# A change to a kernel

A Trainium2 kernel in Tile. Each change is traced through the code before it is run; then its result is given, and at the end why.

## The inputs

From the reference program:

~~~python
D_MODEL = 1024
BATCH = 1
SEQ = 1024
DEPTH = 1
D_MIX = D_MODEL
D_A = D_MIX // 2
D_B = D_MIX - D_A
N_HEADS_A = 4
HEAD_DIM_A = D_A // N_HEADS_A
CHUNK = 128
N_GROUPS_B = 4
GROUP_DIM_B = D_B // N_GROUPS_B
D_IN = 3 * D_A + 2 * D_B
EPS = 1e-6
kernel_name = "hybrid_gmlp_fnet_encoder_layer"
_first_inputs = setup_inputs
_narrow_inputs = setup_inputs
_drawn_inputs = setup_inputs
def setup_inputs(seed: int = 0) -> dict:
    key = jax.random.key(seed)
    ks = jax.random.split(key, 16)
    f32 = jnp.float32
    x = jax.random.normal(ks[0], (BATCH, SEQ, D_MODEL), f32)
    pre_g = 1.0 + 0.02 * jax.random.normal(ks[1], (DEPTH, D_MODEL), f32)
    post_g = 1.0 + 0.02 * jax.random.normal(ks[2], (DEPTH, D_MODEL), f32)
    w_in = jax.random.normal(ks[3], (DEPTH, D_MODEL, D_IN), f32) * D_MODEL ** -0.5
    ln_g = 1.0 + 0.02 * jax.random.normal(ks[4], (DEPTH, D_A), f32)
    ln_b = 0.02 * jax.random.normal(ks[5], (DEPTH, D_A), f32)
    w_s = jax.random.normal(ks[6], (DEPTH, N_HEADS_A, CHUNK, CHUNK), f32) * CHUNK ** -0.5
    b_s = 0.02 * jax.random.normal(ks[7], (DEPTH, N_HEADS_A, CHUNK), f32)
    w_f = jax.random.normal(ks[8], (DEPTH, N_GROUPS_B, GROUP_DIM_B, GROUP_DIM_B), f32) * GROUP_DIM_B ** -0.5
    b_f = 0.02 * jax.random.normal(ks[9], (DEPTH, N_GROUPS_B, GROUP_DIM_B), f32)
    w_out = jax.random.normal(ks[10], (DEPTH, D_MIX, D_MODEL), f32) * D_MIX ** -0.5
    return {"x": x, "pre_g": pre_g, "post_g": post_g, "w_in": w_in,
            "ln_g": ln_g, "ln_b": ln_b, "w_s": w_s, "b_s": b_s,
            "w_f": w_f, "b_f": b_f, "w_out": w_out}
def setup_inputs(seed=0):
    import zlib
    import numpy as np
    out = dict(_first_inputs(seed))
    spreads = {}
    factors = {}
    for name, (base, spread) in spreads.items():
        noise = np.random.default_rng([zlib.crc32(name.encode()), seed]).standard_normal(out[name].shape)
        drawn = base * np.exp(spread * noise) if base else spread * noise
        out[name] = __import__('jax').numpy.asarray(drawn.astype(out[name].dtype))
    for name, factor in factors.items():
        out[name] = (out[name] * factor).astype(out[name].dtype)
    return out
def setup_inputs(seed=0):
    out = dict(_narrow_inputs(seed))
    wider = {'post_g': 4.42, 'ln_g': 7.21, 'ln_b': 6.11, 'b_s': 6.78, 'b_f': 4.28}
    for name, times in wider.items():
        mean = out[name].mean()
        out[name] = (mean + times * (out[name] - mean)).astype(out[name].dtype)
    return out
def setup_inputs(seed=0):
    import zlib
    import numpy as np
    out = dict(_drawn_inputs(seed))
    spreads = {}
    factors = {}
    for name, (base, spread) in spreads.items():
        noise = np.random.default_rng([zlib.crc32(name.encode()), seed]).standard_normal(out[name].shape)
        drawn = base * np.exp(spread * noise) if base else spread * noise
        out[name] = __import__('jax').numpy.asarray(drawn.astype(out[name].dtype))
    for name, factor in factors.items():
        out[name] = (out[name] * factor).astype(out[name].dtype)
    return out
~~~

## The kernel

This version passes the check below.

~~~python
from contextlib import ExitStack
import concourse.bass as bass
import concourse.tile as tile
from concourse import mybir
from concourse.masks import make_identity
from concourse._compat import with_exitstack
F32 = mybir.dt.float32
F32R = mybir.dt.float32r
AF = mybir.ActivationFunctionType
ALU = mybir.AluOpType
PE = mybir.EngineType.PE
P = 128
S = 1024
D = 1024
KT = D // P
EPS = 1e-6
WARM = 8
RSQRT2 = 0.7071067811865476
@with_exitstack
def encoder_layer_kernel(
    ctx: ExitStack,
    tc: tile.TileContext,
    x0: bass.AP,
    xT: bass.AP,
    x: bass.AP,
    w_nat: bass.AP,
    w_fea: bass.AP,
    w_out: bass.AP,
    w_sT: bass.AP,
    w_f: bass.AP,
    b_s: bass.AP,
    post_g: bass.AP,
    dft: bass.AP,
    out: bass.AP,
):
    nc = tc.nc
    big = ctx.enter_context(tc.tile_pool(name="big", bufs=1))
    con = ctx.enter_context(tc.tile_pool(name="con", bufs=1))
    sm = ctx.enter_context(tc.tile_pool(name="sm", bufs=4))
    ps = ctx.enter_context(tc.tile_pool(name="ps", bufs=8, space=bass.MemoryType.PSUM))
    NS = 35
    def slot(name, shape=(P, 1024), dt=F32):
        return big.tile(list(shape), dt, tag="S", name=name, bufs=NS)
    def tmp(name, shape=(P, 1024), dt=F32):
        return big.tile(list(shape), dt, tag="tmp", name=name, bufs=6)
    def raw_slot(name):
        return big.tile([P, 1024], F32, tag="raw", name=name, bufs=4)
    def bank(name):
        return ps.tile([P, 512], F32, tag="ps", name=name)
    def split(src, hi, lo, hi_on_act=True):
        if hi_on_act:
            nc.scalar.copy(hi, src)
        else:
            nc.vector.tensor_copy(hi, src)
        nc.vector.tensor_tensor(lo, src, hi.bitcast(F32), op=ALU.subtract)
    def mm3(o, lh, ll, rh, rl, start, stop):
        nc.tensor.matmul(o, lh, rh, start=start, stop=False)
        nc.tensor.matmul(o, lh, rl, start=False, stop=False)
        nc.tensor.matmul(o, ll, rh, start=False, stop=stop)
    head = big.tile([P, 20 + S], F32, tag="raw", name="head", bufs=4)
    wv0 = raw_slot("wv0")
    nc.sync.dma_start(head[:, 0:276], x0[:, 0:276])
    nc.sync.dma_start(wv0[:, 0:512], w_nat[1, 0])
    nc.sync.dma_start(head[:, 276:1044], x0[:, 276:1044])
    vec_sb = con.tile([P, 20], F32, name="vec_sb")
    nc.vector.tensor_copy(vec_sb, head[:, 0:20])
    pre_g, ln_g, b_f, ln_b = (vec_sb[:, a:b] for a, b in ((0, 8), (8, 12), (12, 16), (16, 20)))
    ones = con.tile([P, P], F32, name="ones")
    nc.vector.memset(ones, 1.0)
    ones_r = con.tile([P, P], F32R, name="ones_r")
    nc.scalar.copy(ones_r, ones)
    expo = con.tile([P, 8], F32, name="expo")
    nc.gpsimd.memset(expo, -0.5)
    eps = con.tile([P, 1], F32, name="eps")
    nc.gpsimd.memset(eps, EPS)
    ident = con.tile([P, P], F32, name="ident")
    make_identity(nc, ident)
    def rsqrt(dst, src):
        nc.gpsimd.tensor_tensor(dst, src, expo[:, 0:src.shape[1]], op=ALU.pow)
    pe_order = tc.manual_schedule(engines={PE})
    ctx.enter_context(pe_order)
    warm = bank("warm")
    for i in range(WARM):
        nc.tensor.matmul(warm[:, 0:P], ones, ones, start=True, stop=True)
    halves = [slice(0, 512), slice(512, 1024)]
    hh, hl, wv = [], [], []
    sq = tmp("sq")
    xs = {}
    def square(kt):
        if kt == 0:
            nc.scalar.activation(sq, xs[kt], AF.Square)
        else:
            sq1 = tmp(f"sq{kt}")
            nc.scalar.activation(sq1, xs[kt], AF.Square)
            nc.vector.tensor_tensor(sq, sq, sq1, op=ALU.add)
    for kt in range(KT):
        if kt == 0:
            xr, pg = head[:, 20:1044], head[:, 0:1]
        else:
            xr = raw_slot(f"xr{kt}")
            nc.sync.dma_start(xr, xT[kt - 1])
            pg = pre_g[:, kt:kt + 1]
        if kt % 2 == 0:
            wr = wv0 if kt == 0 else raw_slot(f"wv{kt}")
            wv.append((slot(f"wvh{kt}", (P, 2, 512), F32R), slot(f"wvl{kt}", (P, 2, 512), F32R)))
        wrv = wr.rearrange("p (k n) -> p k n", k=2)[:, kt % 2]
        wh, wl = (t[:, kt % 2] for t in wv[-1])
        if kt > 0:
            nc.sync.dma_start(wrv, w_nat[1, kt])
        h = slot(f"hh{kt}", dt=F32R)
        l = slot(f"hl{kt}", dt=F32R)
        hh.append(h)
        hl.append(l)
        if kt == 0:
            split(wrv, wh, wl, hi_on_act=False)
        for sl in ([slice(0, 256), slice(256, 640), slice(640, 1024)] if kt == 0 else [slice(0, 1024)]):
            nc.scalar.activation(h[:, sl], xr[:, sl], AF.Copy, scale=pg)
            nc.vector.scalar_tensor_tensor(l[:, sl], xr[:, sl], pg, h[:, sl].bitcast(F32), op0=ALU.mult, op1=ALU.subtract)
        if kt > 0:
            split(wrv, wh, wl)
        if kt > 0:
            square(kt - 1)
        xs[kt] = xr
    square(KT - 1)
    sqh = tmp("sqh", dt=F32R)
    sql = tmp("sql", dt=F32R)
    split(sq, sqh, sql)
    def chunk(t, c):
        return t[:, c * P:(c + 1) * P]
    def row_sum(o, hi, lo, sl):
        nc.tensor.matmul(o, ones_r, hi[:, sl], start=True, stop=False)
        nc.tensor.matmul(o, ones_r, lo[:, sl], start=False, stop=True)
    rcol = con.tile([P, 8], F32, name="rcol")
    msq = con.tile([P, 8], F32, name="msq")
    R = con.tile([P, S], F32, name="R")
    Rq = [sm.tile([P, 512], F32, tag="t", name=f"Rq{i}", bufs=4) for i in range(2)]
    def stat_rows(i):
        prow = bank(f"prow{i}")
        row_sum(prow, sqh, sql, halves[i])
        nc.scalar.copy(Rq[i], prow)
    def diagonal(o, t, scale):
        nc.vector.scalar_tensor_tensor(sm.tile([P, P], F32, name="junk", bufs=2), t, scale, ident, op0=ALU.mult, op1=ALU.mult, accum_out=o)
    def stat_finish():
        for i in range(8):
            diagonal(msq[:, i:i + 1], chunk(Rq[i // 4], i % 4), 1.0 / D)
        nc.vector.tensor_scalar_add(msq, msq, EPS)
        rsqrt(rcol, msq)
    def rstd_row():
        for i, sl in enumerate(halves):
            r = R[:, sl]
            nc.scalar.activation(r, Rq[i], AF.Sqrt, bias=eps, scale=1.0 / D)
            nc.vector.reciprocal(r, r)
            t = sm.tile([P, 512], F32, tag="t", name=f"newton{i}", bufs=4)
            nc.vector.tensor_tensor(t, r, r, op=ALU.mult)
            nc.vector.scalar_tensor_tensor(t, Rq[i], D * EPS, t, op0=ALU.add, op1=ALU.mult)
            nc.vector.tensor_scalar(t, t, -0.5 / D, 1.5, op0=ALU.mult, op1=ALU.add)
            nc.vector.tensor_tensor(r, r, t, op=ALU.mult)
    v = []
    def v_finish(c, pv):
        if c % 2 == 0:
            v.append(slot(f"v{c}", (P, 2, 512)))
        vt = v[-1][:, c % 2]
        nc.scalar.activation(vt, pv, AF.Gelu, scale=rcol[:, c:c + 1])
        st = sm.tile([P, 6], F32, name="st")
        nc.vector.bn_stats(st, vt)
        mv = sm.tile([P, 2], F32, name="mv")
        nc.vector.bn_aggr(mv, st)
        ve = sm.tile([P, 1], F32, name="ve")
        nc.vector.tensor_scalar_add(ve, mv[:, 1:2], EPS)
        rs = sm.tile([P, 1], F32, name="rs")
        rsqrt(rs, ve)
        nc.vector.tensor_scalar(vt, vt, mv[:, 0:1], rs, op0=ALU.subtract, op1=ALU.mult)
    def v_step(pv, c, kt):
        wh, wl = (t[:, kt % 2] for t in wv[kt // 2])
        mm3(pv, chunk(hh[kt], c), chunk(hl[kt], c), wh, wl, kt == 0, kt == KT - 1)
    wz = []
    acc = con.tile([P, 260], F32, name="acc")
    h512 = con.tile([P, KT], F32, name="h512")
    def wz_load(i):
        wr = raw_slot(f"wz{i}")
        wrv = wr.rearrange("p (k n) -> p k n", k=2)
        nc.sync.dma_start(wrv, w_nat[0, 2 * i:2 * i + 2].rearrange("k p n -> p k n"))
        fw = tmp(f"fw{i}", (P, 2, 512))
        w4 = wrv.rearrange("p k (g c) -> p k g c", g=4)
        e4 = fw[:, :, 0:260].rearrange("p k (g c) -> p k g c", g=4)
        o4 = fw[:, :, 260:512].rearrange("p k (g c) -> p k g c", g=4)
        a, b = w4[:, :, :, 1:64], w4[:, :, :, 127:64:-1]
        nc.vector.tensor_tensor(e4[:, :, :, 1:64], a, b, op=ALU.add)
        nc.vector.tensor_tensor(o4, a, b, op=ALU.subtract)
        nc.vector.tensor_copy(e4[:, :, :, 0:65:64], w4[:, :, :, 0:65:64])
        for k in range(2):
            kt = 2 * i + k
            h5 = h512[:, kt:kt + 1]
            nc.vector.tensor_tensor(h5, hh[kt].bitcast(F32)[:, 512:513], hl[kt].bitcast(F32)[:, 512:513], op=ALU.add)
            if kt == 0:
                nc.vector.tensor_scalar_mul(acc, fw[:, k, 0:260], h5)
            else:
                nc.vector.scalar_tensor_tensor(acc, fw[:, k, 0:260], h5, acc, op0=ALU.mult, op1=ALU.add)
        t = slot(f"wzh{i}", (P, 2, 512), F32R), slot(f"wzl{i}", (P, 2, 512), F32R)
        split(fw, *t)
        wz.append(t)
    ws_sb = con.tile([P, 512], F32, name="ws_sb")
    Tb = con.tile([P, 512], F32, name="Tb")
    cs_sb = con.tile([P, 129], F32, name="cs_sb")
    wf_sb = con.tile([P, 512], F32, name="wf_sb")
    def const_load():
        nc.sync.dma_start(ws_sb, w_sT)
        nc.sync.dma_start(Tb, b_s.broadcast_to([P, 512]))
        nc.sync.dma_start(cs_sb, dft[:, 780:909])
        nc.sync.dma_start(wf_sb, w_f)
    def feature_load(f):
        wr = raw_slot(f"wf{f}r")
        nc.sync.dma_start(wr, w_fea[f])
        wh = slot(f"wf{f}h", dt=F32R)
        wl = slot(f"wf{f}l", dt=F32R)
        split(wr, wh, wl)
        return wh, wl
    pvs = [bank(f"pv{c}") for c in range(7)]
    for cs in (range(2), range(2, 5), range(5, 7)):
        for term in range(3):
            for c in cs:
                nc.tensor.matmul(pvs[c], chunk((hl if term == 2 else hh)[0], c), wv[0][term == 1][:, 0], start=term == 0, stop=False)
    for kt in range(1, KT):
        for c in range(7):
            v_step(pvs[c], c, kt)
            if kt == KT - 1:
                v_finish(c, pvs[c])
            if (kt, c) in ((5, 6), (6, 2)):
                stat_rows(kt - 5)
        if kt == 6:
            stat_finish()
            rstd_row()
            wq = [feature_load(0)]
            wz_load(0)
            const_load()
            wz_load(1)
    pv = bank("pv7")
    for kt in range(KT):
        v_step(pv, 7, kt)
    v_finish(7, pv)
    pz = []
    folds = {}
    def z_fold(kt):
        hs = tmp(f"hs{kt}")
        nc.vector.tensor_tensor(hs, hh[kt].bitcast(F32), hl[kt].bitcast(F32), op=ALU.add)
        nc.vector.tensor_tensor(hs, hs, R, op=ALU.mult)
        sd = tmp(f"sd{kt}", (P, 2, 4, P))
        hv = hs.rearrange("p (b a) -> p a b", a=8)
        for i, op in enumerate((ALU.add, ALU.subtract)):
            nc.vector.tensor_tensor(sd[:, i, 1:4], hv[:, 1:4], hv[:, 7:4:-1, ::-1], op=op)
            nc.vector.tensor_tensor(sd[:, i, 0, 1:P], hs[:, 4:512:4], hs[:, 1020:512:-4], op=op)
            nc.vector.tensor_copy(sd[:, i, 0, 0:1], hs[:, 0:1])
        folds[kt] = tmp(f"fh{kt}", (P, 2, 4, P), F32R), tmp(f"fl{kt}", (P, 2, 4, P), F32R)
        split(sd, *folds[kt])
    def z_step(kt):
        if kt == 0:
            pz.extend(bank(f"pz{t}") for t in range(4))
        fh, fl = folds[kt]
        wh, wl = (t[:, kt % 2] for t in wz[kt // 2])
        for t in range(4):
            for i, cs in enumerate((slice(0, 260), slice(260, 512))):
                for j, (l, r) in enumerate(((fh, wh), (fh, wl), (fl, wh))):
                    nc.tensor.matmul(pz[t][:, cs], l[:, i, t], r[:, cs], start=kt == 0 and i == 0 and j == 0, stop=kt == KT - 1 and i == 1 and j == 2, skip_group_check=True)
    z = []
    def z_evac():
        nc.vector.tensor_scalar_mul(acc, acc, R[:, 512:513])
        for t in range(4):
            if t % 2 == 0:
                z.append(slot(f"z{t}", (P, 2, 4, P)))
            zt = z[-1][:, t % 2]
            nc.scalar.copy(zt[:, :, 0:65], pz[t][:, 0:260].rearrange("p (g c) -> p g c", g=4))
            nc.scalar.copy(zt[:, :, 65:P], pz[t][:, 260:512].rearrange("p (g c) -> p g c", g=4))
    Z = []
    def dft_group(g):
        H = tmp(f"H{g}", (P, 10, 65))
        T = tmp(f"T{g}", (P, 10, 65))
        Zm = tmp(f"Zm{g}", (P, 8, 65))
        pa, pb = bank(f"pa{g}"), bank(f"pb{g}")
        def mm(o, lhsT, c0, c1, first, last):
            nc.tensor.matmul(o, lhsT, dft_sb[:, c0:c1], start=first, stop=last, skip_group_check=True)
        mm(pa[:, 0:260], z[0][:, 0, g], 0, 260, True, False)
        mm(pa[0:65, 0:260].rearrange("p (m r k) -> p m r k", m=2, r=2)[:, :, 0], acc[:, g * 65:g * 65 + 65], 650, 780, False, False)
        mm(pa[:, 260:390], z[1][:, 0, g], 390, 520, False, True)
        mm(pb[:, 0:130], z[0][:, 1, g], 260, 390, True, False)
        mm(pb[:, 130:260], z[1][:, 1, g], 520, 650, False, True)
        nc.scalar.copy(H[:, 0:6], pa[:, 0:390].rearrange("p (a k) -> p a k", a=6))
        nc.scalar.copy(H[:, 6:10], pb[:, 0:260].rearrange("p (a k) -> p a k", a=4))
        def tt(o, a, b, op):
            nc.vector.tensor_tensor(o, a, b, op=op)
        def stt(o, n, c, e):
            nc.vector.scalar_tensor_tensor(o, n, c, e, op0=ALU.mult, op1=ALU.add)
        tt(T[:, 0:2], H[:, 6:8], H[:, 8:10], ALU.add)
        tt(T[:, 2:4], H[:, 6:8], H[:, 8:10], ALU.subtract)
        h, t, q = H[64:P], T[64:P], Zm[64:P]
        tt(t[:, 4:6], h[:, 1:4:2], h[:, 5:3:-1], ALU.add)
        tt(t[:, 6:8], h[:, 1:4:2], h[:, 5:3:-1], ALU.subtract)
        tt(t[:, 8], t[:, 3], t[:, 0], ALU.add)
        tt(t[:, 9], t[:, 3], t[:, 0], ALU.subtract)
        tt(q[:, 0:7:6], t[:, 4:8:2], t[:, 1:3], ALU.add)
        tt(q[:, 4:1:-2], t[:, 4:8:2], t[:, 1:3], ALU.subtract)
        stt(q[:, 7:0:-6], t[:, 8:10], RSQRT2, t[:, 5:8:2])
        stt(q[:, 3:6:2], t[:, 8:10], -RSQRT2, t[:, 5:8:2])
        h, t, q = H[0:65], T[0:65], Zm[0:65]
        tt(t[:, 4:6], h[:, 0:3:2], h[:, 4:6], ALU.add)
        tt(t[:, 6:8], h[:, 0:3:2], h[:, 4:6], ALU.subtract)
        tt(t[:, 8], t[:, 1], t[:, 2], ALU.add)
        tt(t[:, 9], t[:, 1], t[:, 2], ALU.subtract)
        tt(q[:, 0:3:2], t[:, 4:8:2], t[:, 0:4:3], ALU.add)
        tt(q[:, 4:7:2], t[:, 4:8:2], t[:, 0:4:3], ALU.subtract)
        stt(q[:, 1:4:2], t[:, 8:10], RSQRT2, t[:, 5:8:2])
        stt(q[:, 5:8:2], t[:, 8:10], -RSQRT2, t[:, 5:8:2])
        zs = slot(f"Z{g}", (P, 2, 8, 65), F32R)
        split(Zm, zs[:, 0], zs[:, 1])
        Z.append(zs)
    cw = {}
    def channel_split():
        wfs = slot("wfs", (P, 2, 512), F32R)
        css = slot("css", (P, 2, P), F32R)
        split(wf_sb, wfs[:, 0], wfs[:, 1])
        split(cs_sb[:, 0:P], css[:, 0], css[:, 1])
        cw["w"], cw["c"] = wfs, css
    def channel_dft():
        ch = slot("cwh", (P, 2, 512), F32R)
        cl = slot("cwl", (P, 2, 512), F32R)
        pc = bank("pc")
        mm3(pc, cw["c"][:, 0], cw["c"][:, 1], cw["w"][:, 0], cw["w"][:, 1], True, True)
        split(pc, ch[:, 0], cl[:, 0])
        for t in (ch, cl):
            nc.vector.tensor_scalar_mul(t[:, 1], t[:, 0].bitcast(F32), cs_sb[:, 128:129])
        cw["m"] = ch, cl
    def gate_bias():
        pt = bank("pt")
        row_sum(pt, wss[:, 0], wss[:, 1], slice(0, 512))
        for hd in range(4):
            sl = slice(hd * P, (hd + 1) * P)
            nc.vector.scalar_tensor_tensor(Tb[:, sl], pt[:, sl], ln_b[:, hd:hd + 1], Tb[:, sl], op0=ALU.mult, op1=ALU.add)
    wss = slot("wss", (P, 2, 512), F32R)
    split(ws_sb, wss[:, 0], wss[:, 1])
    wz_load(2)
    wq.append(feature_load(1))
    wz_load(3)
    def feature_tile(f, epilogue, between=None):
        wh, wl = wq[f]
        for half, sl in enumerate(halves):
            pf = bank(f"pf{f}{half}")
            for kt in range(KT):
                ks = slice(kt * P, (kt + 1) * P)
                mm3(pf, wh[:, ks], wl[:, ks], hh[kt][:, sl], hl[kt][:, sl], kt == 0, kt == KT - 1)
            if between and half == 0:
                between()
            epilogue(half, sl, pf)
            after(2 * f + half)
        if f + 2 < 12:
            wq.append(feature_load(f + 2))
    Bf = []
    def fourier_group(g):
        Bg = tmp(f"B{g}", (P, 8, P))
        Bf.append(Bg)
        gs = slice(g * P, (g + 1) * P)
        ch, cl = cw["m"]
        for half in range(2):
            ks = slice(half * 4, half * 4 + 4)
            po = [bank(f"po{g}{half}{i}") for i in range(2)]
            for i in range(2):
                mm3(po[i][:, 0:260], ch[:, i, gs], cl[:, i, gs], Z[g][:, 0, ks], Z[g][:, 1, ks], True, True)
            p0, p1 = (p[:, 0:260].rearrange("p (k n) -> p k n", k=4) for p in po)
            nc.scalar.activation(Bg[:, ks, 0:65], p0, AF.Identity, bias=b_f[:, g:g + 1])
            lo = 4 - half * 4
            rev = Bg[:, lo:lo + 4, 127:64:-1][:, ::-1, :]
            nc.vector.tensor_scalar_add(rev, p1[:, :, 1:64], b_f[:, g:g + 1])
    A = {}
    def gate_head(hd, first):
        if first:
            gate_bias()
        A[hd] = slot(f"A{hd}")
        hs = slice(hd * P, (hd + 1) * P)
        tb = Tb[:, hs].unsqueeze(1).broadcast_to([P, 4, P])
        for half, sl in enumerate(halves):
            pg = bank(f"pg{hd}{half}")
            for i in range(4):
                c = half * 4 + i
                nc.tensor.matmul(pg[:, i * P:(i + 1) * P], v[c // 2][:, c % 2, hs], ws_sb[:, hs], start=i == 0, stop=i == 3, skip_group_check=True)
            nc.vector.scalar_tensor_tensor(A[hd][:, sl].rearrange("p (c n) -> p c n", c=4), pg.rearrange("p (c n) -> p c n", c=4), ln_g[:, hd:hd + 1], tb, op0=ALU.mult, op1=ALU.add)
    mh, ml = [], []
    def scaled(pf, sl, func):
        t = sm.tile([P, 512], F32, tag="t", name="t", bufs=4)
        nc.vector.tensor_tensor(t, pf, R[:, sl], op=ALU.mult)
        nc.scalar.activation(t, t, func)
        return t
    def u_epilogue(f):
        def run(half, sl, pf):
            t = scaled(pf, sl, AF.Gelu)
            nc.vector.tensor_tensor(A[f][:, sl], A[f][:, sl], t, op=ALU.mult)
        return run
    def g_epilogue(f, src):
        m0 = slot(f"mh{f}", dt=F32R)
        m1 = slot(f"ml{f}", dt=F32R)
        mh.append(m0)
        ml.append(m1)
        def run(half, sl, pf):
            t = scaled(pf, sl, AF.Silu)
            nc.vector.tensor_tensor(t, t, src[:, sl], op=ALU.mult)
            split(t, m0[:, sl], m1[:, sl])
        return run
    z_at = {2: 0, 3: 1, 5: 2, 6: 3, 8: 4, 9: 5, 11: 6, 12: 7}
    dft_sb = slot("dft_sb", (P, 780))
    def after(i):
        if i in z_at:
            z_step(z_at[i])
            if z_at[i] < 6:
                z_fold(z_at[i] + 2)
        if i == 9:
            channel_split()
        if i == 12:
            channel_dft()
            z_evac()
        if 13 <= i <= 16:
            dft_group(i - 13)
        if 14 <= i <= 17:
            fourier_group(i - 14)
    nc.sync.dma_start(dft_sb, dft[:, 0:780])
    for kt in range(2):
        z_fold(kt)
    for f in range(4):
        feature_tile(f, u_epilogue(f), lambda: gate_head(f, f == 0))
    for f in range(4, 8):
        feature_tile(f, g_epilogue(f - 4, A[f - 4]))
    woh, wol = [[], []], [[], []]
    def out_load(half, i):
        wr = raw_slot(f"wo{half}{i}")
        wrv = wr.rearrange("p (k n) -> p k n", k=2)
        nc.sync.dma_start(wrv, w_out[2 * i:2 * i + 2, :, half * 512:(half + 1) * 512].rearrange("k p n -> p k n"))
        wh = slot(f"wo{half}{i}h", (P, 2, 512), F32R)
        wl = slot(f"wo{half}{i}l", (P, 2, 512), F32R)
        split(wrv, wh, wl)
        woh[half].append(wh)
        wol[half].append(wl)
    for f in range(8, 12):
        feature_tile(f, g_epilogue(f - 4, Bf[f - 8].rearrange("p k n -> p (k n)")))
        out_load(0, f - 8)
    for i in range(4):
        out_load(1, i)
    pg_sb = tmp("pg_sb")
    nc.sync.dma_start(pg_sb, post_g.broadcast_to([P, D]))
    nc.vector.tensor_scalar_mul(pg_sb, pg_sb, float(D) ** 0.5)
    x_t = x.rearrange("(c p) d -> c p d", c=8)
    out_t = out.rearrange("(c p) d -> c p d", c=8)
    xin, yt, ssq = {}, {}, {}
    def x_load(i):
        xin[i] = raw_slot(f"x{i}")
        nc.sync.dma_start(xin[i], x_t[i])
    def y_part(i, j, lo, hi):
        w = hi - lo
        half, a = lo // 512, lo % 512
        py = bank(f"py{i}{j}")[:, 0:w]
        ss = slice(i * P, (i + 1) * P)
        for e in range(8):
            mm3(py, mh[e][:, ss], ml[e][:, ss], woh[half][e // 2][:, e % 2, a:a + w], wol[half][e // 2][:, e % 2, a:a + w], e == 0, e == 7)
        if j == 0:
            ssq[i] = sm.tile([P, 4], F32, name="ssq")
            yt[i] = tmp(f"y{i}")
        jk = sm.tile([P, 512], F32, tag="t", name="jk", bufs=4)
        nc.scalar.activation(jk[:, 0:w], py, AF.Square, accum_out=ssq[i][:, j:j + 1])
        return py
    def y_scale(i, py, lo, hi):
        nc.vector.tensor_tensor(yt[i][:, lo:hi], py, pg_sb[:, lo:hi], op=ALU.mult)
    def y_tile(i, parts, outs):
        n = len(parts)
        part = sm.tile([P, 1], F32, name="part")
        rs = sm.tile([P, 1], F32, name="rsy")
        for j, (lo, hi) in enumerate(parts):
            py = y_part(i, j, lo, hi)
            if j < n - 1:
                y_scale(i, py, lo, hi)
                prev = D * EPS if j == 0 else part
                nc.vector.tensor_scalar_add(part, ssq[i][:, j:j + 1], prev)
            yield
        nc.vector.tensor_tensor(part, ssq[i][:, n - 1:n], part, op=ALU.add)
        rsqrt(rs, part)
        y_scale(i, py, lo, hi)
        for lo, hi in outs:
            nc.vector.scalar_tensor_tensor(yt[i][:, lo:hi], yt[i][:, lo:hi], rs, xin[i][:, lo:hi], op0=ALU.mult, op1=ALU.add)
            nc.sync.dma_start(out_t[i][:, lo:hi], yt[i][:, lo:hi])
        yield
    parts = [(0, 512), (512, 1024)]
    for i in range(3):
        x_load(i)
    first = [y_tile(i, parts, [(0, D)]) for i in range(2)]
    for _ in range(3):
        for g in first:
            next(g)
    for i in range(2, 8):
        if i > 2:
            x_load(i)
        last = i == 7
        for _ in y_tile(i, [(0, 512), (512, 768), (768, 1024)] if last else parts, parts if last else [(0, D)]):
            pass
def _dft_consts():
    import numpy as np
    r, k2, c = np.arange(128), np.arange(65), np.arange(128)
    def cis(s):
        a = 2 * np.pi * ((s[:, None] * k2[None, :]) % 1024) / 1024
        return np.stack([np.cos(a), -np.sin(a)], axis=1)
    u = cis(4 * r)
    sign = np.where(r % 2 == 0, 1.0, -1.0)[:, None, None]
    m = [u, sign * u, cis(1 + 8 * r), cis(2 + 8 * r), cis(3 + 8 * r)]
    alt = np.broadcast_to(np.where(k2 % 2 == 0, 1.0, -1.0), (128, 2, 65))
    b = 2 * np.pi * ((c[:, None] * np.where(r <= 64, r, r - 64)[None, :]) % 128) / 128
    n = 1.0 / np.sqrt(1024.0 * 128.0)
    cs = n * np.where(r <= 64, np.cos(b), np.sin(b))
    parts = [t.reshape(128, 130) for t in m + [alt]] + [cs, np.where(r <= 64, 1.0, -1.0)[:, None]]
    return np.concatenate(parts, axis=1).astype(np.float32)
def kernel(**inputs):
    import numpy as np
    import concourse.bacc as _bacc
    from concourse.bass_utils import run_bass_kernel_spmd as _run
    a = {k: np.asarray(v) for k, v in inputs.items()}
    x = a["x"][0]
    w = a["w_in"][0]
    u, v, ga, z, gb = (w[:, i * 512:(i + 1) * 512] for i in range(5))
    fea = np.concatenate([u, ga, gb], axis=1).reshape(8, 128, 12, 128).transpose(2, 1, 0, 3).reshape(12, 128, 1024)
    arrays = {
        "x0": np.concatenate([a["pre_g"].reshape(8, 128).T, a["ln_g"].reshape(4, 128).T, a["b_f"].reshape(4, 128).T, a["ln_b"].reshape(4, 128).T, x.T[0:128]], axis=1),
        "xT": x.T[128:].reshape(7, 128, 1024),
        "x": x,
        "w_nat": np.stack([z.reshape(8, 128, 512), v.reshape(8, 128, 512)]),
        "w_fea": fea,
        "w_out": a["w_out"][0].reshape(8, 128, 1024),
        "w_sT": a["w_s"][0].transpose(2, 0, 1).reshape(128, 512),
        "w_f": a["w_f"][0].transpose(1, 0, 2).reshape(128, 512),
        "b_s": a["b_s"].reshape(1, 512),
        "post_g": a["post_g"].reshape(1, 1024),
        "dft": _dft_consts(),
    }
    arrays = {f"in_{k}": np.ascontiguousarray(v) for k, v in arrays.items()}
    nc = _bacc.Bacc("TRN2", target_bir_lowering=False, num_devices=1)
    args = {k[3:]: nc.dram_tensor(k, v.shape, mybir.dt.from_np(v.dtype), kind="ExternalInput").ap() for k, v in arrays.items()}
    args["out"] = nc.dram_tensor("out_0", (S, D), F32, kind="ExternalOutput").ap()
    with tile.TileContext(nc) as tc:
        encoder_layer_kernel(tc, **args)
    r = _run(nc, [arrays], core_ids=[0])
    return r.results[0]["out_0"].reshape(1, S, D)
~~~

## The check

Each version is built for the chip and then run in the instruction-level simulator with its race detector on. The run must end, and the outputs must be finite and agree with the reference within bounds. A version can fail by a data race, a semaphore race, a deadlock, NaN or inf, wrong values, a read of memory that it has not written, or a refusal by the build. The simulator fills memory that was never written with NaN and refuses most reads of bytes that still belong to an earlier tile. Tile gives a tile its slot at its first write; tiles of one tag take their slots in the order in which the code first writes them, while other ready work may be reordered; a deadlock over slots is found when the kernel is built.

## Change 1, to the kernel above

~~~diff
--- before.py
+++ after.py
@@ -15,6 +15,9 @@
 KT = D // P
 EPS = 1e-6
 WARM = 8
+GATE_AT = (2, 4, 6, 8)
+Z_AT = (3, 5, 6, 7, 9, 10, 12, 13)
+DFT0 = 14
 RSQRT2 = 0.7071067811865476
 @with_exitstack
 def encoder_layer_kernel(
@@ -148,8 +151,7 @@
     def rstd_row():
         for i, sl in enumerate(halves):
             r = R[:, sl]
-            nc.scalar.activation(r, Rq[i], AF.Sqrt, bias=eps, scale=1.0 / D)
-            nc.vector.reciprocal(r, r)
+            nc.scalar.activation(r, Rq[i], AF.Abs_reciprocal_sqrt, bias=eps, scale=1.0 / D)
             t = sm.tile([P, 512], F32, tag="t", name=f"newton{i}", bufs=4)
             nc.vector.tensor_tensor(t, r, r, op=ALU.mult)
             nc.vector.scalar_tensor_tensor(t, Rq[i], D * EPS, t, op0=ALU.add, op1=ALU.mult)
@@ -339,15 +341,13 @@
     wz_load(2)
     wq.append(feature_load(1))
     wz_load(3)
-    def feature_tile(f, epilogue, between=None):
+    def feature_tile(f, epilogue):
         wh, wl = wq[f]
         for half, sl in enumerate(halves):
             pf = bank(f"pf{f}{half}")
             for kt in range(KT):
                 ks = slice(kt * P, (kt + 1) * P)
                 mm3(pf, wh[:, ks], wl[:, ks], hh[kt][:, sl], hl[kt][:, sl], kt == 0, kt == KT - 1)
-            if between and half == 0:
-                between()
             epilogue(half, sl, pf)
             after(2 * f + half)
         if f + 2 < 12:
@@ -368,11 +368,8 @@
             lo = 4 - half * 4
             rev = Bg[:, lo:lo + 4, 127:64:-1][:, ::-1, :]
             nc.vector.tensor_scalar_add(rev, p1[:, :, 1:64], b_f[:, g:g + 1])
-    A = {}
-    def gate_head(hd, first):
-        if first:
-            gate_bias()
-        A[hd] = slot(f"A{hd}")
+    U = []
+    def gate_head(hd):
         hs = slice(hd * P, (hd + 1) * P)
         tb = Tb[:, hs].unsqueeze(1).broadcast_to([P, 4, P])
         for half, sl in enumerate(halves):
@@ -380,17 +377,16 @@
             for i in range(4):
                 c = half * 4 + i
                 nc.tensor.matmul(pg[:, i * P:(i + 1) * P], v[c // 2][:, c % 2, hs], ws_sb[:, hs], start=i == 0, stop=i == 3, skip_group_check=True)
-            nc.vector.scalar_tensor_tensor(A[hd][:, sl].rearrange("p (c n) -> p c n", c=4), pg.rearrange("p (c n) -> p c n", c=4), ln_g[:, hd:hd + 1], tb, op0=ALU.mult, op1=ALU.add)
+            t = sm.tile([P, 512], F32, tag="t", name="gate", bufs=4)
+            nc.vector.scalar_tensor_tensor(t.rearrange("p (c n) -> p c n", c=4), pg.rearrange("p (c n) -> p c n", c=4), ln_g[:, hd:hd + 1], tb, op0=ALU.mult, op1=ALU.add)
+            nc.vector.tensor_tensor(U[hd][:, sl], U[hd][:, sl], t, op=ALU.mult)
     mh, ml = [], []
-    def scaled(pf, sl, func):
-        t = sm.tile([P, 512], F32, tag="t", name="t", bufs=4)
-        nc.vector.tensor_tensor(t, pf, R[:, sl], op=ALU.mult)
-        nc.scalar.activation(t, t, func)
-        return t
     def u_epilogue(f):
+        U.append(slot(f"U{f}"))
         def run(half, sl, pf):
-            t = scaled(pf, sl, AF.Gelu)
-            nc.vector.tensor_tensor(A[f][:, sl], A[f][:, sl], t, op=ALU.mult)
+            t = sm.tile([P, 512], F32, tag="t", name="t", bufs=4)
+            nc.vector.tensor_tensor(t, pf, R[:, sl], op=ALU.mult)
+            nc.scalar.activation(U[f][:, sl], t, AF.Gelu)
         return run
     def g_epilogue(f, src):
         m0 = slot(f"mh{f}", dt=F32R)
@@ -398,33 +394,41 @@
         mh.append(m0)
         ml.append(m1)
         def run(half, sl, pf):
-            t = scaled(pf, sl, AF.Silu)
+            t = sm.tile([P, 512], F32, tag="t", name="t", bufs=4)
+            nc.vector.tensor_tensor(t, pf, R[:, sl], op=ALU.mult)
+            nc.scalar.activation(t, t, AF.Silu)
             nc.vector.tensor_tensor(t, t, src[:, sl], op=ALU.mult)
             split(t, m0[:, sl], m1[:, sl])
         return run
-    z_at = {2: 0, 3: 1, 5: 2, 6: 3, 8: 4, 9: 5, 11: 6, 12: 7}
+    gate_at = GATE_AT
+    z_at = Z_AT
     dft_sb = slot("dft_sb", (P, 780))
     def after(i):
+        if i == 1:
+            gate_bias()
+        if i in gate_at:
+            gate_head(gate_at.index(i))
         if i in z_at:
-            z_step(z_at[i])
-            if z_at[i] < 6:
-                z_fold(z_at[i] + 2)
+            kt = z_at.index(i)
+            z_step(kt)
+            if kt < 6:
+                z_fold(kt + 2)
         if i == 9:
             channel_split()
-        if i == 12:
+        if i == z_at[-1]:
             channel_dft()
             z_evac()
-        if 13 <= i <= 16:
-            dft_group(i - 13)
-        if 14 <= i <= 17:
-            fourier_group(i - 14)
+        if i - DFT0 in range(4):
+            dft_group(i - DFT0)
+        if i - DFT0 - 1 in range(4):
+            fourier_group(i - DFT0 - 1)
     nc.sync.dma_start(dft_sb, dft[:, 0:780])
     for kt in range(2):
         z_fold(kt)
     for f in range(4):
-        feature_tile(f, u_epilogue(f), lambda: gate_head(f, f == 0))
+        feature_tile(f, u_epilogue(f))
     for f in range(4, 8):
-        feature_tile(f, g_epilogue(f - 4, A[f - 4]))
+        feature_tile(f, g_epilogue(f - 4, U[f - 4]))
     woh, wol = [[], []], [[], []]
     def out_load(half, i):
         wr = raw_slot(f"wo{half}{i}")
~~~

### Trace

1. The hunks in order.
 - Constants: `GATE_AT`, `Z_AT`, `DFT0`.
 - `rstd_row`: `Sqrt` plus `reciprocal` becomes one `AF.Abs_reciprocal_sqrt` into `R`.
 - `feature_tile`: the `between` call is dropped.
 - `gate_head`: `A[hd]` (tag `S`) goes; a `gate` tile of tag `t` (4 buffers) is written from `pg`, then multiplied into `U[hd]`.
 - `scaled` goes; `u_epilogue` writes Gelu directly into `U{f}` (tag `S`, 35 slots); `g_epilogue` inlines the same work.
 - `after`: `gate_bias` at 1, gates at 2, 4, 6, 8, z steps at 3, 5, 6, 7, 9, 10, 12, 13, `channel_dft` and `z_evac` at 13, DFT groups at 14 to 17, Fourier groups at 15 to 18.
 - The drivers pass `U[f - 4]` in place of `A[f - 4]`.

2. `Abs_reciprocal_sqrt` reads `Rq[i]` with `bias=eps, scale=1.0 / D`, giving 1/sqrt(mean + eps), the value that the two removed instructions gave. Is it precise enough? The Trainium skill's ScalarE page warns of accuracy issues in `Rsqrt` and `Reciprocal` but does not say anything of this function. The kept lines compute r·(1.5 − 0.5·(mean+eps)·r²), one Newton step: a relative error e becomes about 1.5e², so 1e-3 shrinks to about 1.5e-6. The argument is positive, so the absolute value changes nothing. Operands are SBUF fp32. What stays open is only whether the name is accepted by the build.

3. Who writes `U` before it is read? `u_epilogue(f)` appends `U[f]` before `feature_tile(f)` runs. `U[0]` is written at i=0 and 1, `gate_head(0)` runs at 2; `U[1]` at 2, 3, gate at 4; `U[2]` at 4, 5, gate at 6; `U[3]` at 6, 7, gate at 8. `g_epilogue(0, U[0])` first reads at 8, after gate 0. `U[3]` is read at 14 and 15, after gate 3. Arithmetic: U = gelu(u)·(gate) is the old product with its factors swapped. `gate_bias` at 1 finishes `Tb` in program order before gate 0, and Tile tracks that dependence.

4. Names and indices of the later schedule: `Bf[f - 8]` is evaluated before features 8, 9, 10, 11, that is after i=15, 17, 19, 21. `fourier_group(0)` runs at 15, 1 at 16, 2 at 17, 3 at 18. Each exists. Folds: step 0 at 3 makes fold 2, step 1 at 5 makes fold 3, used at 6 and 7; step 5 at 10 makes fold 7, used at 13. `z_evac` at 13 precedes `dft_group(0)` at 14, and `channel_dft` at 13 follows `channel_split` at 9. Closed.

5. PSUM: four `pz` banks are live from i=3 to 13, leaving four. At i=4: `pf`, `pg10`, `pg11`, then the next `pf`: four, and each frees by a VectorE read. At 13, `pc` plus `pf` fits. From 14, `pz` is released: `pf16`, `pa2`, `pb2`, four `po`, `pf17` make eight, and `pa3` reuses `pf16`, whose evacuation goes to a `t` tile. Each `pg` is read only after its four matmuls, as before.

6. Tag `S`, the tight one. First writes: 24 for `hh`, `hl`, `wv`; `wf0` 26; `wz0`, `wz1` 30; four `v` 34; `wss` 35; `wz2` 37; `wf1` 39; `wz3` 41; `dft_sb` 42; `U0` 43. The eight `wv` tiles give 35+8=43. Fits exactly. `wf2` takes 44 and 45, `U1` 46; releases of `wf0` and `wss` (gate bias at 1) give 46. `wf3` 48, with `wf1` released: 48.

7. `U2` is number 49 at i=4, with capacity 48. The next release is `wz0`, by `z_step(1)`, now at 5 instead of 3. Does that close a cycle? `U2`'s Gelu waits for PE's z step at 5. PE before it needs `pg10`, `pg11` (reading `v`, `ws_sb`), then `pf5` with `wf2` (already placed), then `folds[1]`, written before the features. None needs `U2`. VectorE evacuates `pf4` into `t4`; gate tiles multiply into `U1`, complete; `t5` is the fourth buffer of tag `t`. Even an ACT queue stopped on `U2` does not stop that PE path. So this is a wait, and capacity becomes 50.

8. Onwards: `wf4` 50, 51 against 52 (`wf2` released); `U3` 52; `wf5` 54 against 54; `mh0`, `ml0` 56 against 56 (`wz1` freed at 7). Gate 3 at 8 frees four `v`: 60. `wfs`, `css` 58; `wf6` 60 against 62; `mh1` pair 62; `wf7` 64 against 68 (`wz2`, `wf5`, `U0`, `U1`); third pair 66; `cwh`, `cwl` 68 and two `z` tiles 70 against 70 or more; `wf8` 72; fourth pair 74; `Z0` 75; capacity 75, then 78 with `wf7` and `U3` at 15, against `Z1` 76. Fourier 0 gives 79; `wf9` is 78.

9. At i=16, `mh4` is 79 and `ml4` 80: `ml4` waits for `Z1`, released by `fourier_group(1)` at 16. That PE work needs `Z1`, `cw`, banks and `B1`, not `ml4`. `Z2` is 81 and follows `ml4`: `wf8` is released by `pf17`'s matmuls, ahead on PE of `fourier_group(2)`, the first reader of `Z2`; `dft_group(3)` also releases `z` and `dft_sb`: 85. `Z3` 82, `wf10` 84, `wo00` 86 (`Z2` released). `mh5`, `ml5` 88 come with `fourier_group(3)` at 18, which frees `Z3`, `cwh`, `cwl`: 89. Further waits, `wf11` 90, `wo01` 92, `mh6` pair 94, `wo02` 96, `mh7` pair 98, clear through `wf9` (91), `wf10` (93) and the `hh`, `hl` pairs that `pf23`'s matmuls release one after another (95, 97, 99); `t20` to `t23` fit four buffers, and PE needs no slot to finish `pf23`.

10. Does the `tmp` tag (6 buffers) join that wait? While `Z2` waits, `Zm2` is held beside `B0`, `B1`; `H3`, `T3`, `Zm3` take the other three, since `H2` and `T2` free without `Z2`. `B2` comes after `Z2` is split and takes a freed buffer. `dft_group(3)`'s matmuls are not stopped. Closed.

11. Rest of tag `t`: `Rq` and `newton` tiles are finished within `rstd_row`. `gate` is written by the first instruction, read by the second and freed after it; both run on VectorE with Tile's semaphores. In `pg`·`ln_g`+`tb` only one tensor input is in PSUM, as the Trainium skill's PSUM page allows; the `U` multiply is all SBUF at partition 0. No pool grows.

12. Weighing: dataflow order, indices and banks close. The riskiest access is `U2`'s first write, short of a slot until `z_step(1)` at 5; it closes because nothing before that step on PE depends on `U2`. Remaining doubts are a builder that orders slots more strictly and the acceptance of the new activation function. The forecast is a pass.

Verdict before the run: it passes the check (chance of passing: 82 in 100).

### Result

The version passed the check.

## Why change 1 passed

A near version read memory that it had not written, or went out of bounds:

~~~text
RuntimeError: Attempt to read data for sbuf tensor U2_854 (id: 167) accessed memory that's potentially conflicting with
  - wf2h_713 (line 46, id: 151)
~~~

From that version to this one:

~~~diff
--- before.py
+++ after.py
@@ -16,5 +16,5 @@
 EPS = 1e-6
 WARM = 8
-GATE_AT = (2, 3, 4, 6)
+GATE_AT = (2, 4, 6, 8)
 Z_AT = (3, 5, 6, 7, 9, 10, 12, 13)
 DFT0 = 14
~~~

The weakest place is when `gate_head(hd)` first touches `U[hd]`. Its `tensor_tensor(U[hd][:, sl], U[hd][:, sl], t, op=ALU.mult)` reads both halves, while `nc.scalar.activation(U[f][:, sl], t, AF.Gelu)` writes only one half per value of `i`: U[f] is complete after the epilogue at i = 2f + 1. So gate hd must be placed at 2·hd + 1 or later. `GATE_AT = (2, 4, 6, 8)` keeps this, because the completing values are 1, 3, 5, 7.

The near version's `(2, 3, 4, 6)` places gate 2 at 4. There `U[2]` holds only columns 0:512, and the gate's second half reads columns 512:1024 before the Gelu at 5 writes them. Gate 3 at 6 has the same fault. The message names `U2` and `wf2h`: the unwritten half still counts as the earlier tile's bytes. That follows from the printed program order together with the checker's stated rule on reads of an earlier tile's bytes; Tile orders a read after earlier writes and cannot invent one that the code issues later.

That `U2` is given `wf2h`'s slot also fits this version, since the last `pf21` matmuls release it; this version's own slot map is not printed.

On a chip. No chip run of this version is shown, and a pass in the simulator leaves that open.

The trace in hindsight. Step 3 decided it: gate 2 at 6 follows the writes of `U[2]` at 4 and 5, and gate 3 at 8 follows 6 and 7. Recounted, it holds.

Step 7 is false in "The next release is `wz0`, by `z_step(1)`". `feature_tile(2)` issues the last `pf21` matmuls before `after(5)` calls `z_step(1)`, so `wf2` is released first, lifting capacity from 48 to 50; `wz0` then gives 52. The near version's message, with the same `Z_AT`, names `wf2h` under `U2`. The same error is in step 7's "`U2`'s Gelu waits for PE's z step at 5" and in step 12's "short of a slot until `z_step(1)` at 5". The no-cycle conclusion still stands, as those matmuls do not need `U2`.

The pass settles the build's acceptance of `Abs_reciprocal_sqrt`, its accuracy in the simulator after the Newton step, and the slot order.

To carry over. When a consumer that reads a whole tile is moved to a numbered point in a schedule, check that point against the last partial write of the tile: here gate hd needs i of at least 2·hd + 1.
